# A change to a kernel

A Trainium2 kernel in raw Bass. Each change is traced through the code before it is run; then its result is given, and at the end why.

## The inputs

From the reference program:

~~~python
D_MODEL = 1024
BATCH = 1
SEQ = 512
DEPTH = 1
HEAD_DIM = 64
ATTN_GROUPS = ((128, 1), (512, 4), (2048, 16))
HEADS_PER_GROUP = 4
N_ATTN_HEADS = HEADS_PER_GROUP * len(ATTN_GROUPS)
ATTN_WIDTH = N_ATTN_HEADS * HEAD_DIM
BLK = 128
ROPE_THETA = 10000.0
SGU_CHUNK = 128
SGU_GROUPS = 12
SGU_GROUP_DIM = 64
SGU_WIDTH = SGU_GROUPS * SGU_GROUP_DIM
IN_WIDTH = 3 * ATTN_WIDTH + 2 * SGU_WIDTH + 2 * D_MODEL
SPLITS = (ATTN_WIDTH, 2 * ATTN_WIDTH, 3 * ATTN_WIDTH, 3 * ATTN_WIDTH + 2 * SGU_WIDTH, 3 * ATTN_WIDTH + 2 * SGU_WIDTH + D_MODEL)
N_EXPERTS = 32
TOP_K = 4
D_EXPERT = D_MODEL
SWIGLU_LIMIT = 7.0
SWIGLU_ALPHA = 1.702
MOE_BLOCK = 128
EPS = 1e-6
NEG_INF = -1e30
kernel_name = "hybrid_dilated_attn_sgu_moe"
_drawn_inputs = setup_inputs
def setup_inputs(seed: int = 0) -> dict:
    key = jax.random.key(seed)
    ks = jax.random.split(key, 20)
    f32 = jnp.float32
    nrm = lambda k, shape, scale: jax.random.normal(k, shape, f32) * scale
    x = jax.random.normal(ks[0], (BATCH, SEQ, D_MODEL), f32)
    offset = jax.random.randint(ks[1], (BATCH, 1), 0, 1024, dtype=jnp.int32)
    positions = offset + jnp.arange(SEQ, dtype=jnp.int32)[None, :]
    return {
        "x": x,
        "positions": positions,
        "norm1_g": 1.0 + nrm(ks[2], (DEPTH, D_MODEL), 0.02),
        "w_in": nrm(ks[3], (DEPTH, D_MODEL, IN_WIDTH), D_MODEL ** -0.5),
        "q_norm_g": 1.0 + nrm(ks[4], (DEPTH, HEAD_DIM), 0.02),
        "k_norm_g": 1.0 + nrm(ks[5], (DEPTH, HEAD_DIM), 0.02),
        "sgu_ln_g": 1.0 + nrm(ks[6], (DEPTH, SGU_WIDTH), 0.02),
        "sgu_ln_b": nrm(ks[7], (DEPTH, SGU_WIDTH), 0.02),
        "w_spatial": nrm(ks[8], (DEPTH, SGU_GROUPS, SGU_CHUNK, SGU_CHUNK), SGU_CHUNK ** -0.5),
        "b_spatial": 1.0 + nrm(ks[9], (DEPTH, SGU_GROUPS, SGU_CHUNK), 0.1),
        "w_branch_a": nrm(ks[10], (DEPTH, ATTN_WIDTH, D_MODEL), ATTN_WIDTH ** -0.5),
        "w_branch_b": nrm(ks[11], (DEPTH, SGU_WIDTH, D_MODEL), SGU_WIDTH ** -0.5),
        "w_out": nrm(ks[12], (DEPTH, D_MODEL, D_MODEL), D_MODEL ** -0.5),
        "norm2_g": 1.0 + nrm(ks[13], (DEPTH, D_MODEL), 0.02),
        "w_router": nrm(ks[14], (DEPTH, D_MODEL, N_EXPERTS), D_MODEL ** -0.5),
        "b_router": nrm(ks[15], (DEPTH, N_EXPERTS), 0.01),
        "w_gate_up": nrm(ks[16], (DEPTH, N_EXPERTS, D_MODEL, 2 * D_EXPERT), D_MODEL ** -0.5),
        "b_gate_up": nrm(ks[17], (DEPTH, N_EXPERTS, 2 * D_EXPERT), 0.01),
        "w_down": nrm(ks[18], (DEPTH, N_EXPERTS, D_EXPERT, D_MODEL), D_EXPERT ** -0.5),
        "b_down": nrm(ks[19], (DEPTH, N_EXPERTS, D_MODEL), 0.01),
    }
def setup_inputs(seed=0):
    import zlib
    import numpy as np
    out = dict(_drawn_inputs(seed))
    spreads = {}
    factors = {'q_norm_g': 5.157, 'k_norm_g': 7.281, 'b_gate_up': 8.0, 'b_down': 8.0, 'sgu_ln_b': 3.037}
    for name, (base, spread) in spreads.items():
        noise = np.random.default_rng([zlib.crc32(name.encode()), seed]).standard_normal(out[name].shape)
        drawn = base * np.exp(spread * noise) if base else spread * noise
        out[name] = __import__('jax').numpy.asarray(drawn.astype(out[name].dtype))
    for name, factor in factors.items():
        out[name] = (out[name] * factor).astype(out[name].dtype)
    return out
~~~

## The kernel

This version passes the check below. Parts that the changes do not touch are left out, as marked.

~~~python
from contextlib import ExitStack
import numpy as np
import concourse.bass as bass
from concourse import mybir
P = 128
F32 = mybir.dt.float32
F32R = mybir.dt.float32r
I32 = mybir.dt.int32
U32 = mybir.dt.uint32
ALU = mybir.AluOpType
ACT = mybir.ActivationFunctionType
AX_X = mybir.AxisListType.X
WIDTHS = (64, 96, 128)
# ... lines 14 to 30 left out
    def __init__(self, eng, sem, before=0):
        self.eng, self.sem, self.before, self.n = eng, sem, before, 0
# ... lines 33 to 36 left out
def hybrid_layer(nc, x, positions, norm1_g, w_in, q_norm_g, k_norm_g, sgu_ln_g, sgu_ln_b, w_spatial,
                 b_spatial, w_branch_a, w_branch_b, w_out, norm2_g, w_router, b_router, w_gate_up,
                 b_gate_up, w_down, b_down, out):
    _, T, D = x.shape
    TT = T // P
    KD = D // P
    HD = q_norm_g.shape[1]
    HALF = HD // 2
    AW = w_branch_a.shape[1]
    KA = AW // P
    HEADS = AW // HD
    GROUPS = 3
    HPG = HEADS // GROUPS
    GW = HPG * HD
    SG = w_spatial.shape[1]
    SW = SG * HD
# ... lines 53 to 56 left out
    CW = 256
    PAIRS = D // CW
# ... lines 59 to 61 left out
    SCALE = float(HD) ** -0.5
    LIMIT, ALPHA = 7.0, 1.702
    COL_V = 3 * AW + SW
    COL_U = 3 * AW
    COL_GA = 3 * AW + 2 * SW
    COL_GB = COL_GA + D
# ... lines 68 to 70 left out
    with ExitStack() as ctx:
        def sb(name, shape, dt=F32):
            return ctx.enter_context(nc.sbuf_tensor(name, shape, dt))
        def sem(name):
            return ctx.enter_context(nc.semaphore(name))
        SLOT = 2 * F
        WORK = 20480
        with ExitStack() as parts:
            def part(name, tiles, width):
                return parts.enter_context(nc.sbuf_tensor(name, [P, tiles, width], F32R))
            merged_high = part("merged_high", KD, T)
            buf_h1 = part("buf_h1", KD, CW)
            attn_high = part("attn_high", KA, T)
            buf_h2 = part("buf_h2", KD, CW)
            buf_h3 = part("buf_h3", KD, CW)
            sgu_high = part("sgu_high", KA, T)
            buf_s = [part(f"buf_s{s}", KD, CW) for s in range(4)]
            h_high = part("h_high", KD, T)
            h_low = part("h_low", KD, T)
            merged_low = part("merged_low", KD, T)
            buf_h0 = part("buf_h0", KD, CW)
            attn_low = part("attn_low", KA, T)
            sgu_low = part("sgu_low", KA, T)
        ring = sb("ring", [P, RING, SLOT])
        flat = ring[:, :, :].rearrange("p s n -> p (s n)")
        qk = flat[:, 0:2 * TT * AW].rearrange("p (k t n) -> p k t n", k=2, t=TT)
        at = 2 * TT * AW
        vtok = flat[:, at:at + TT * AW].rearrange("p (t n) -> p t n", t=TT)
        at += TT * AW
        utok = flat[:, at:at + TT * SW].rearrange("p (t n) -> p t n", t=TT)
        at += TT * SW
        ztok = flat[:, at:at + TT * SW].rearrange("p (t n) -> p t n", t=TT)
        assert at + TT * SW <= 8 * SLOT
        xr = flat[:, 0:TT * D].rearrange("p (t n) -> p t n", t=TT)
        trig = flat[:, TT * D:TT * D + 4 * 8 * HALF].rearrange("p (a u c) -> p a u c", a=4, c=HALF)
        at_h2 = KD * T + CH + KA * T
# ... lines 107 to 121 stand in the diff
        wsp_raw = work[:, o_a:o_a + SG * P].rearrange("p (g s) -> p g s", g=SG)
        bsp_raw = work[0:SG, o_a + SG * P:o_a + SG * P + P]
        lnb = work[:, o_s:o_s + 2 * SW].rearrange("p (a n) -> p a n", a=2)
        hf = work[:, o_a:o_a + TT * D].rearrange("p (t n) -> p t n", t=TT)
        hfT = work[:, o_h:o_h + KD * T].rearrange("p (k t) -> p k t", k=KD)
        xgT = work[:, o_qk:o_qk + KD * P].rearrange("p (k c) -> p k c", k=KD)
        yrow = work[:, o_qk + D:o_qk + 2 * D]
        xg_tok = work[:, o_qk + 4 * D:o_qk + 5 * D]
        gu_tok = work[:, o_qk + 2 * D:o_qk + 4 * D].rearrange("p (b n) -> p b n", b=4)
        bsum = work[:, o_h:o_h + TT * D].rearrange("p (t n) -> p t n", t=TT)
        gate = work[:, o_h:o_h + D].rearrange("p (k c) -> p k c", k=KF)
# ... lines 133 to 143 left out
        sc = sb("sc", [P, 2, 1024])
# ... lines 145 to 147 left out
        ident = sb("ident", [P, P])
        upper = sb("upper", [P, P])
        ones = sb("ones", [P, P])
        wspT = sb("wspT", [P, SG, P])
# ... lines 152 to 159 left out
        pick = sb("pick", [HPG, 2, P])
        bsp = sb("bsp", [P, SG])
# ... lines 162 to 206 left out
        bank = ctx.enter_context(nc.psum_tensor("bank", [P, 8, 512], F32))
        y_acc = nc.dram_tensor("y_acc", [T + P, D], F32, kind="Internal").ap()
        hf_rows = nc.dram_tensor("hf_rows", [T + P, D], F32, kind="Internal").ap()
        y_halves = y_acc.rearrange("t (h n) -> (t h) n", h=2)
        s_x, s_g1, s_small, s_g2, s_bdn = (
            sem("x_loaded"), sem("g1_loaded"), sem("small_loaded"), sem("g2_loaded"), sem("bdn_loaded"))
        psum_clear, trig_ready, trig_done = sem("psum_clear"), sem("trig_ready"), sem("trig_done")
# ... lines 214 to 220 stand in the diff
        dve_step, act_step, pool_step = sem("dve_step"), sem("act_step"), sem("pool_step")
        dve_moe = sem("dve_moe_step")
        rms_sum, rms_var, rms_root, xr_ready = sem("rms_sum"), sem("rms_var"), sem("rms_root"), sem("xr_ready")
        setup_t, setup_e = sem("setup_transposed"), sem("setup_evacuated")
        hT_t, hT_e = sem("hT_transposed"), sem("hT_evacuated")
        proj_done, proj_read = sem("proj_done"), sem("proj_read")
# ... lines 227 to 229 left out
        score_done, max_done, prob_done = sem("score_done"), sem("max_done"), sem("prob_done")
        pt_t, pt_e, o_done, o_read = sem("probT_done"), sem("probT_evacuated"), sem("o_done"), sem("o_read")
        ztok_ready, utok_ready, ln_var, ln_root, ln_done = (
            sem("z_gelu"), sem("u_gelu"), sem("ln_var"), sem("ln_root"), sem("ln_done"))
        ml_t, ml_e, gexp_in, gexp, wrow_ready = sem("ml_t"), sem("ml_e"), sem("gexp_in"), sem("gexp"), sem("wrow_ready")
        mix_done, mix_read = sem("mix_done"), sem("mix_read")
        spread_done, spread_read = sem("spread_done"), sem("spread_read")
        sgu_t, sgu_e = sem("sgu_transposed"), sem("sgu_evacuated")
        gate_done, gate_read, y_done, y_read = sem("gate_done"), sem("gate_read"), sem("branch_done"), sem("branch_read")
        part_b, merged = sem("part_b"), sem("merged")
# ... lines 240 to 278 left out
        CONSTS = 5
# ... lines 280 to 286 left out
        def heads(ap, width):
            return ap[:, 0:HPG * width].rearrange("p (h w) -> p h w", h=HPG)
# ... lines 289 to 292 left out
        def chunk_src(n):
            if n < 9:
                return w_in, n * CW, KD
            if n < 12:
                return w_in, COL_V + (n - 9) * CW, KD
            if n < 15:
# ... lines 299 to 310 stand in the diff
        def high_at(n):
            return n % 3 if n < 9 else (n - 9) % 2 if n < 15 else 3 + (n - 15) % 4
        def k_tiles(n):
# ... lines 314 to 316 left out
        def low(n):
            return low_mem[raw_at(n)][:, 0:k_tiles(n), :]
        def high(n):
            return high_mem[high_at(n)][:, 0:k_tiles(n), :]
        def chunk_used(n):
            if n < 15:
                return proj_done, TT * (n + 1)
            if n < 15 + 4 * PAIRS:
                i, part = divmod(n - 15, 4)
                return (gate_done, y_done)[part // 2], 4 * i + 2 * (part % 2) + 2
            return out_done, OUT_ORDER.index((TT - 1, n - 15 - 4 * PAIRS)) + 1
        chunk_turn = [sum(raw_at(m) == raw_at(n) for m in range(n + 1)) for n in range(CHUNKS)]
        def split_high(eng, n, loaded=None):
            eng.wait_ge(s_chunk[raw_at(n)], 16 * chunk_turn[n] if loaded is None else loaded)
            eng.copy(high(n), raw(n)).then_inc(high_made, 1)
        def split_low(eng, n, made=None):
            eng.wait_ge(high_made, n + 1 if made is None else made)
            eng.tensor_tensor(low(n), raw(n), high(n).bitcast(F32), ALU.subtract).then_inc(low_made, 1)
        @block.sync
        def _(sp):
            for t in range(TT):
                sp.dma_start(xs[:, t, :], x[0, t * P:(t + 1) * P, :]).then_inc(s_x, 16)
            last = {}
            for n in range(CHUNKS):
                w, c, k = chunk_src(n)
                at = raw_at(n)
                if at in last:
                    sp.wait_ge(*chunk_used(last[at]))
# ... lines 345 to 358 left out
            branches, outs = (y_done, 4 * PAIRS), [chunk_used(CHUNKS - PAIRS + c) for c in range(PAIRS)]
# ... lines 360 to 364 left out
            sp.wait_ge(y_read, 4 + 4 * PAIRS)
# ... lines 366 to 395 left out
        def _(pool):
            step = Steps(pool, pool_step)
            pool.sem_inc(rows_free, 1)
            pool.sem_inc(merged, 1)
            step(pool.memset(ident[:, :], 0.0))
            pool.affine_select(out=ident[:, :], in_=ident[:, :], compare_op=ALU.not_equal, fill=1.0, base=0,
                               pattern=[[-1, P]], channel_multiplier=1).then_inc(consts, 1)
# ... lines 403 to 407 left out
            ins.then_inc(consts, 1)
# ... lines 409 to 421 left out
            pool.iota(pcol[:, 1:2], pattern=[[1, 1]], base=T + 1, channel_multiplier=1,
                      allow_small_or_imprecise_dtypes=True).then_inc(consts, 1)
            step(pool.memset(pick[:, :, :], 1.0))
            pool.affine_select(out=pick[:, :, :].rearrange("p i (a d) -> p i a d", a=2),
                               in_=pick[:, :, :].rearrange("p i (a d) -> p i a d", a=2),
                               compare_op=ALU.is_equal, fill=0.0, base=0,
                               pattern=[[-1, 2], [-2, 2], [0, HD]], channel_multiplier=1).then_inc(consts, 1)
# ... lines 429 to 431 left out
            pool.affine_select(out=wsp_raw, in_=wsp_raw, compare_op=ALU.is_ge, fill=0.0, base=0,
                               pattern=[[0, SG], [-1, P]], channel_multiplier=1).then_inc(consts, 1)
            split_low(pool, 2)
            for kind in range(2):
                for n in range(3 * kind + 3, 3 * kind + 6):
                    split_low(pool, n)
                for t in range(TT):
                    pool.wait_ge(scaled, kind * TT + t + 1)
                    v = qk[:, kind, t, :].rearrange("p (h d) -> p h d", d=HD)
                    pool.tensor_tensor(v, v, qkg[:, kind, :].unsqueeze(1).to_broadcast([P, HEADS, HD]),
                                       ALU.mult).then_inc(gained, 1)
            for n in range(9, 15):
                split_low(pool, n)
            for t in range(TT):
# ... lines 446 to 456 stand in the diff
                    pool.tensor_tensor(m, m, pt[:, jj * T:jj * T + T], ALU.add).then_inc(merged, 1)
                for jj in range(2):
                    pool.wait_ge(merged_split, 2 * i + jj + 1)
                    m = mergedT[:, bass.ds(2 * i + jj, 1), :].rearrange("p a t -> p (a t)")
# ... lines 461 to 467 stand in the diff
                      allow_small_or_imprecise_dtypes=True)
            pool.iota(slots_twice, pattern=[[0, 2], [1, HW]], base=0, channel_multiplier=0,
                      allow_small_or_imprecise_dtypes=True)
# ... lines 471 to 474 left out
            def gather(cls):
                rows = slice(0, WIDTHS[cls])
                pool.indirect_dma_start(xg_tok[rows, :], None, hf_rows,
                                        bass.IndirectOffsetOnAxis(ap=idx_next[rows, 0:1], axis=0)
# ... lines 479 to 482 left out
            pool.sem_inc(gather_turn, 1)
# ... lines 484 to 487 left out
            with pool.Fori(0, items) as i:
# ... lines 489 to 491 left out
                pool.sem_inc(gather_turn, 1)
# ... lines 493 to 495 left out
                pool.sem_inc(add_turn, 1)
# ... lines 497 to 504 left out
                pool.sem_inc(rows_free, 1)
        @block.scalar
        def _(ae):
            ae.sem_inc(yrow_ready, 1)
            ae.dma_start(g1[:, :], norm1_g[0].rearrange("(k p) -> p k", p=P),
                         allow_slow_non_contiguous=True).then_inc(s_g1, 16)
            for dst, src in smalls:
                ae.dma_start(dst, src, allow_slow_non_contiguous=True).then_inc(s_small, 16)
# ... lines 513 to 521 left out
            for k in range(KD):
                ae.wait_ge(hT_t, k + 1)
                ae.activation(h_high[:, k, :], bank[:, k % 4, :], ACT.Copy, scale=g1[:, k:k + 1]).then_inc(hT_high, 1)
            ae.sem_inc(proj_read, 2)
            for kind in range(3):
                for g in range(GROUPS):
                    for t in range(TT):
                        n = kind * 12 + g * TT + t
                        ae.wait_ge(proj_done, n + 1)
                        dst = (qk[:, kind] if kind < 2 else vtok)[:, t, g * GW:(g + 1) * GW]
                        ae.copy(dst, bank[:, n % 2, 0:CW]).then_inc(proj_read, 1)
# ... lines 533 to 538 left out
                if kind < 2:
                    ae.wait_ge(proj_read, 2 + 12 * (kind + 1))
                    for t in range(TT):
# ... lines 542 to 544 left out
                        ae.activation(sc[:, m % 2, 0:AW], qk[:, kind, t, :], ACT.Square).then_inc(sq_done, 1)
                    ae.wait_ge(hvar, kind + 1)
                    ae.activation(hss[:, kind], hss[:, kind], ACT.Sqrt).then_inc(hroot, 1)
            for b in range(SETUP):
                ae.wait_ge(setup_t, b + 1)
                src = bank[:, 4 + b % 4, :]
# ... lines 551 to 565 left out
            for s in range(SLOTS):
                if s < 12:
                    ae.wait_ge(pair_t, s + 1)
                    g, r = divmod(s, 4)
                    ae.copy(qkT[:, (r // 2) * KA + 2 * g + r % 2, :], bank[:, 6, :]).then_inc(pair_e, 1)
                if s < 24:
                    ae.wait_ge(proj_done, 36 + s + 1)
                    c, t = divmod(s, TT)
                    dst = ztok if c < 3 else utok
                    ae.copy(dst[:, t, (c % 3) * CW:(c % 3 + 1) * CW], bank[:, s % 2, 0:CW]).then_inc(proj_read, 1)
                    if t == 1 and 0 < c < 5:
                        split_high(ae, 10 + c)
                if s % 2 == 1 and 5 <= s < 29:
                    exps((s - 5) // 2)
                if s == 12 or s == 24:
                    half, ready = (ztok, ztok_ready) if s == 12 else (utok, utok_ready)
# ... lines 582 to 628 stand in the diff
                    ae.wait_ge(y_read, 4 + 4 * PAIRS)
                else:
                    ae.wait_ge(rms2_sum, t)
# ... lines 632 to 648 left out
            ae.activation(ge, ge, ACT.Exp).then_inc(topexp, 1)
            ae.wait_ge(gatesT_t, 1)
            ae.copy(gatesT, bank[0:E, 7, :]).then_inc(gatesT_e, 1)
            for t in range(TT):
                ae.wait_ge(bsum_done, t + 1)
                b = 2 * (t % 2)
                ae.copy(bsum[:, t, :], bank[:, b:b + 2, :].rearrange("p a n -> p (a n)")).then_inc(bsum_read, 1)
# ... lines 656 to 663 left out
            with ae.Fori(0, items) as i:
                cls = ae.value_load(meta_i[0:1, bass.ds(i + 2 * MI, 1)], min_val=0, max_val=2)
                def gates_part(N):
                    for h in range(2):
                        ae.wait_ge(gu_done, 2 * i + h + 1)
                        ae.copy(gu_tok[:, h, :], bank[:, h, :]).then_inc(gu_out_a, 1)
                        ae.wait_ge(gated, 2 * i + h + 1)
                        ae.activation(sg[:, 4 * h:4 * h + 4, 0:N], gate[:, 4 * h:4 * h + 4, 0:N], ACT.Sigmoid,
                                      scale=ALPHA).then_inc(sig_done, 1)
# ... lines 673 to 675 left out
                def scale_rows(dst, src):
# ... lines 677 to 679 left out
                    ae.activation(dst, src, ACT.Copy, scale=slot_now[:, 1:2]).then_inc(yrow_ready, 1)
# ... lines 681 to 685 left out
        def _(ve):
# ... lines 687 to 691 left out
            ve.tensor_scalar(rs[:, :], ss[:, :], 1.0 / D, EPS, ALU.mult, ALU.add).then_inc(rms_var, 1)
            ve.wait_ge(rms_root, 1)
            step(ve.reciprocal(rs[:, :], rs[:, :]))
            for t in range(TT):
                ve.tensor_scalar(xr[:, t, :], xs[:, t, :], rs[:, t:t + 1], None, ALU.mult).then_inc(xr_ready, 1)
# ... lines 697 to 701 left out
            ve.wait_ge(consts, 3)
# ... lines 703 to 705 left out
            ve.wait_ge(consts, 2)
# ... lines 707 to 711 left out
            for which, dst in ((0, trig[:, 2]), (1, trig[:, 3])):
# ... lines 713 to 715 left out
                src = ang
                for part in TWO_PI:
                    step(ve.scalar_tensor_tensor(out=dst, in0=n_t, scalar=-part, in1=src, op0=ALU.mult, op1=ALU.add))
                    src = dst
                step(ve.tensor_scalar(dst, dst, 0.5 * float(np.pi) * which, PI_IN, ALU.add, ALU.min))
                step(ve.tensor_scalar(dst, dst, -PI_IN, None, ALU.max))
            ve.sem_inc(trig_ready, 1)
            ve.wait_ge(trig_done, 2)
            for kind in range(2):
# ... lines 725 to 733 left out
                ve.tensor_scalar(hss[:, kind], hss[:, kind], 1.0 / HD, EPS, ALU.mult, ALU.add).then_inc(hvar, 1)
                ve.wait_ge(hroot, kind + 1)
                step(ve.reciprocal(hss[:, kind], hss[:, kind]))
                for t in range(TT):
                    ve.tensor_tensor(q4(t), q4(t), hss[:, kind, t, :].unsqueeze(2).to_broadcast([P, HEADS, HD]),
                                     ALU.mult).then_inc(scaled, 1)
                for t in range(TT):
# ... lines 741 to 753 left out
                    ve.sem_inc(roped, 1)
            def mask_max(u):
                W = unit_width(u)
                ve.wait_ge(score_done, u + 1)
# ... lines 758 to 762 left out
                step(ve.tensor_reduce(mstat[:, u, :], heads(sc[:, u % 2, :], W), AX_X, ALU.max))
                ve.tensor_scalar(nmstat[:, u, :], mstat[:, u, :], -SCALE, None, ALU.mult).then_inc(max_done, 1)
            def read_pt(u):
                ve.wait_ge(pt_t, u + 1)
                ve.wait_ge(o_done, u)
                n = HPG * unit_width(u)
                ve.tensor_copy(pt[:, 0:n], bank[:, 4:6, :].rearrange("p a n -> p (a n)")[:, 0:n]).then_inc(pt_e, 1)
            def read_o(u):
                g, j = divmod(u, 4)
                ve.wait_ge(o_done, u + 1)
# ... lines 773 to 778 stand in the diff
                if s % 2 == 1 and 7 <= s < 31:
# ... lines 780 to 785 stand in the diff
                        ve.bn_stats(bn[:, t, 0, :], ztok[:, t, 0:SW // 2])
                        step(ve.bn_stats(bn[:, t, 1, :], ztok[:, t, SW // 2:SW]))
                        step(ve.bn_aggr(mv[:, t, :], bn[:, t, :, :]))
                        ve.tensor_scalar(mv[:, t, 1:2], mv[:, t, 1:2], EPS, None, ALU.add).then_inc(ln_var, 1)
                if s == 18:
                    ve.wait_ge(ln_root, 1)
                    step(ve.reciprocal(mv[:, :, 1], mv[:, :, 1]))
# ... lines 793 to 844 stand in the diff
                ve.wait_ge(out_done, n + 1)
                v = xs[:, t, c * CW:(c + 1) * CW]
                ve.tensor_tensor(v, v, bank[:, n % 2, 0:CW], ALU.add).then_inc(out_read, 1)
            def norm_var(t):
                ve.wait_ge(rms2_sum, t + 1)
                ve.tensor_scalar(rs[:, t:t + 1], ss[:, t:t + 1], 1.0 / D, EPS, ALU.mult, ALU.add).then_inc(rms2_var, 1)
            def norm_hf(t):
                ve.wait_ge(rms2_root, t + 1)
                step(ve.reciprocal(rs[:, t:t + 1], rs[:, t:t + 1]))
                ve.scalar_tensor_tensor(out=hf[:, t, :], in0=xs[:, t, :], scalar=rs[:, t:t + 1], in1=g2b,
                                        op0=ALU.mult, op1=ALU.mult).then_inc(hf_ready, 1)
            norms = {x1_at[0] + 2: (norm_var, 0), x1_at[0] + 3: (norm_hf, 0), x1_at[0] + 4: (norm_var, 1),
                     x1_at[0] + 5: (norm_hf, 1), x1_at[2] + 1: (norm_var, 2), x1_at[2] + 2: (norm_hf, 2)}
            for n in range(len(OUT_ORDER)):
# ... lines 859 to 861 left out
                if n in norms:
                    part, t = norms[n]
# ... lines 864 to 874 left out
            ve.tensor_tensor(ge, top[:, :, 0:TOPK], top[:, :, 0:1].to_broadcast([P, TT, TOPK]),
                             ALU.subtract).then_inc(topd, 1)
# ... lines 877 to 950 left out
            with ve.Fori(0, items) as i:
# ... lines 952 to 967 left out
                def add_bias(dst, b, cls, bias):
                    src = bank[:, b, :].rearrange("p (k c) -> p k c", k=4)
                    if cls == 0:
                        b, src = 3, bank[:, 2 + b % 2, :].rearrange("p (k a c) -> p k a c", k=4, a=2)[:, :, b // 2, :]
# ... lines 972 to 976 left out
                    if b == 1:
                        rest = slice(0, 3, 2)
                        split = "p k (c w) -> p k c w"
# ... lines 980 to 997 left out
                def experts_part(cls):
                    step_v.n = n_steps
                    if cls == 0:
                        ve.scalar_tensor_tensor(out=idx[:, :], in0=row_f, scalar=2.0, in1=pcol[:, 2:3],
                                                op0=ALU.mult, op1=ALU.add).then_inc(now_ready, 1)
                        ve.sem_inc(gu_out_b, 2)
# ... lines 1004 to 1013 left out
        def _(pe):
            pe.wait_ge(psum_clear, 1)
            pe.wait_ge(consts, 1)
# ... lines 1017 to 1024 left out
            def three_passes(out_ap, high_a, low_a, high_b, low_b, first, last):
                pe.matmul(out_ap, high_a, high_b, start=first, stop=False)
                pe.matmul(out_ap, high_a, low_b, start=False, stop=False)
                return pe.matmul(out_ap, low_a, high_b, start=False, stop=last)
            def project(out_bank, group, t, n):
                wh, wl = high(n), low(n)
# ... lines 1031 to 1035 left out
            with pe.Fori(0, 3) as kind:
                for g in range(GROUPS):
                    pe.wait_ge(low_made, 3 * kind + g + 1)
                    for t in range(TT):
                        n = g * TT + t
                        pe.wait_ge(proj_read, 12 * kind + n + 1)
                        project(n % 2, g, t, g).then_inc(proj_done, 1)
            pe.wait_ge(consts, CONSTS)
            pe.wait_ge(s_small, 16 * SMALL)
            for b in range(SETUP):
                if b >= 4:
                    pe.wait_ge(setup_e, b - 3)
                for a in range(4):
                    dst = bank[:, 4 + b % 4, :]
# ... lines 1050 to 1068 left out
            def scores(u):
# ... lines 1070 to 1079 left out
                ins.then_inc(score_done, 1)
            def transpose_p(u):
# ... lines 1082 to 1084 left out
                dst = bank[:, 4:6, :].rearrange("p a n -> p (a n)")
# ... lines 1086 to 1102 left out
            for s in range(SLOTS):
                if s < 24:
                    c, t = divmod(s, TT)
                    if t == 0:
                        pe.wait_ge(low_made, 9 + c + 1)
                    pe.wait_ge(proj_read, 36 + s + 1)
# ... lines 1109 to 1112 left out
                if s % 2 == 1 and 5 <= s < 29:
                    scores((s - 5) // 2)
                if s % 2 == 1 and 7 <= s < 31:
# ... lines 1116 to 1165 stand in the diff
                pe.wait_ge(low_made, m + 1)
                if n >= 2:
                    pe.wait_ge(out_read, n - 1)
# ... lines 1169 to 1175 stand in the diff
            def transpose_hf(t):
                pe.wait_ge(hf_ready, t + 1)
                if t >= 2:
                    pe.wait_ge(hf_e, t - 1)
                for k in range(KD):
                    ins = pe.transpose(bank[:, 2 + 4 * (t % 2) + k // 4, (k % 4) * P:(k % 4 + 1) * P],
                                       hf[:, t, k * P:(k + 1) * P], ident[:, :])
# ... lines 1183 to 1190 left out
            for n in range(len(OUT_ORDER)):
                out_product(n)
                if n in router:
                    part, t = router[n]
# ... lines 1195 to 1340 left out
~~~

## The check

Each version is built for the chip and then run in the instruction-level simulator with its race detector on. The run must end, and the outputs must be finite and agree with the reference within bounds. A version can fail by a data race, a semaphore race, a deadlock, NaN or inf, wrong values, a read of memory that it has not written, or a refusal by the build. The simulator fills memory that was never written with NaN and refuses most reads of bytes that still belong to an earlier tile.

## Change 1, to the kernel above

~~~diff
--- before.py
+++ after.py
@@ -107,15 +107,13 @@
         raw_mem = [flat[:, (8 + s) * SLOT:(9 + s) * SLOT] for s in range(4)] + [flat[:, at_h2:at_h2 + CH]]
         low_mem = buf_s + [buf_h2]
         high_mem = [buf_s[2], buf_s[3], buf_h3, buf_h0, buf_h1, buf_h2, buf_h3]
-        mlrow = flat[0:HPG, 0:6 * T].rearrange("p (a g t) -> p a g t", a=2, g=GROUPS)
-        wrow = flat[0:HPG, 6 * T:9 * T].rearrange("p (g t) -> p g t", g=GROUPS)
-        mrow = flat[0:HPG, 9 * T:10 * T]
-        drow = flat[0:HPG, 10 * T:11 * T]
         work = sb("work", [P, WORK])
         o_x, o_h, o_qk, o_a, o_s = 0, 4096, 8192, 14336, 17408
         xs = work[:, o_x:o_x + TT * D].rearrange("p (t n) -> p t n", t=TT)
         qkT = work[:, o_qk:o_qk + 12 * T].rearrange("p (k t) -> p k t", k=12)
         mergedT = work[:, o_qk:o_qk + KD * T].rearrange("p (k t) -> p k t", k=KD)
+        rows = work[0:HPG, o_qk:o_qk + 8 * T].rearrange("p (r t) -> p r t", t=T)
+        mrows, lrows, mrow, drow = rows[:, 0:GROUPS], rows[:, GROUPS:2 * GROUPS], rows[:, 6], rows[:, 7]
         attnT = work[:, o_a:o_a + KA * T].rearrange("p (k t) -> p k t", k=KA)
         bias_raw = work[0:E, o_qk:o_qk + 2 * F]
         bdn = work[0:E, o_qk + (KD * T) + D:o_qk + (KD * T) + 2 * D]
@@ -214,7 +212,7 @@
         consts2, ln_scaled = sem("moe_consts_made"), sem("ln_scaled")
         s_chunk = [sem(f"chunk_loaded{s}") for s in range(5)]
         high_made, low_made = sem("chunk_high_made"), sem("chunk_low_made")
-        attn_rest = sem("attn_low")
+        attn_rest, last_split, last_rest, last_merged = sem("attn_low"), sem("last_merged_high"), sem("last_merged_low"), sem("last_merged")
         hT_high, attn_split, sgu_split, merged_split, merged_rest = (
             sem("hT_high"), sem("attn_high"), sem("sgu_high"), sem("merged_high"), sem("merged_low"))
         consts = sem("consts_made")
@@ -299,12 +297,14 @@
                 return w_in, COL_U + (n - 12) * CW, KD
             if n < 15 + 4 * PAIRS:
                 i, s = divmod(n - 15, 4)
-                w, c, k = [(w_in, COL_GA, KD), (w_in, COL_GB, KD), (w_branch_a, 0, KA), (w_branch_b, 0, KA)][s]
+                w, c, k = [(w_in, COL_GB, KD), (w_in, COL_GA, KD), (w_branch_b, 0, KA), (w_branch_a, 0, KA)][s]
                 return w, c + i * CW, k
             return w_out, (n - 15 - 4 * PAIRS) * CW, KD
         CHUNKS = 15 + 5 * PAIRS
         OUT_ORDER = [(t, c) for t in (0, 1) for c in range(PAIRS - 1)] + [(0, PAIRS - 1), (1, PAIRS - 1)]
         OUT_ORDER += [(t, c) for t in (2, 3) for c in range(PAIRS)]
+        BANK_OF = (0, 1, 2, 3, 6, 7)
+        SPREAD_BANK = (2, 3, 6, 7, 2, 3)
         x1_at = [OUT_ORDER.index((t, PAIRS - 1)) for t in range(TT)]
         def raw_at(n):
             return (0, 1, 4)[n % 3] if n < 9 else (n - 9) % 2 if n < 15 else (n - 15) % 4
@@ -446,11 +446,15 @@
                 pool.wait_ge(ln_scaled, t + 1)
                 step(pool.tensor_tensor(ztok[:, t, :], ztok[:, t, :], lnb[:, 0, :], ALU.mult))
                 pool.tensor_tensor(ztok[:, t, :], ztok[:, t, :], lnb[:, 1, :], ALU.add).then_inc(ln_done, 1)
-            split_low(pool, 15)
-            split_low(pool, 16)
-            with pool.Fori(0, PAIRS) as i:
-                for part in (2, 3, 0, 1):
-                    split_low(pool, 15 + part, 4 * i + 16 + part + (4 if part < 2 else 0))
+            for n in range(15, 19):
+                split_low(pool, n)
+            for k in range(KA):
+                pool.wait_ge(attn_split, k + 1)
+                pool.tensor_tensor(attn_low[:, k, :], attnT[:, k, :], attn_high[:, k, :].bitcast(F32),
+                                   ALU.subtract).then_inc(attn_rest, 1)
+            with pool.Fori(0, PAIRS - 1) as i:
+                for part in range(3):
+                    split_low(pool, 19 + part, 4 * i + 20 + part)
                 for jj in range(2):
                     pool.wait_ge(part_b, 2 * i + jj + 1)
                     m = mergedT[:, bass.ds(2 * i + jj, 1), :].rearrange("p a t -> p (a t)")
@@ -461,7 +465,8 @@
                     m_high = merged_high[:, bass.ds(2 * i + jj, 1), :].rearrange("p a t -> p (a t)")
                     m_low = merged_low[:, bass.ds(2 * i + jj, 1), :].rearrange("p a t -> p (a t)")
                     pool.tensor_tensor(m_low, m, m_high.bitcast(F32), ALU.subtract).then_inc(merged_rest, 1)
-            for n in (17 + 4 * PAIRS, 18 + 4 * PAIRS):
+                split_low(pool, 22, 4 * i + 23)
+            for n in range(15 + 4 * PAIRS, CHUNKS):
                 split_low(pool, n)
             pool.wait_ge(out_done, 1)
             pool.iota(slots_iota, pattern=[[1, T]], base=0, channel_multiplier=0,
@@ -582,47 +587,60 @@
                     ae.wait_ge(proj_read, 2 + 36 + s)
                     for t in range(TT):
                         ae.activation(half[:, t, :], half[:, t, :], ACT.Gelu).then_inc(ready, 1)
+                if s == 29:
+                    ae.wait_ge(score_done, 12)
+                    split_high(ae, 15)
+                if s == 30:
+                    split_high(ae, 16)
                 if s == 16:
                     ae.wait_ge(ln_var, TT)
                     ae.activation(mv[:, :, 1], mv[:, :, 1], ACT.Sqrt).then_inc(ln_root, 1)
             for a in range(2):
                 for g in range(GROUPS):
                     ae.wait_ge(ml_t, 3 * a + g + 1)
-                    src, dst = bank[0:HPG, 2 + 3 * a + g, :], mlrow[:, a, g, :]
+                    src, dst = bank[0:HPG, 2 + 3 * a + g, :], rows[:, 3 * a + g]
                     if g > 0:
                         dst = dst.rearrange("p (m s) -> p s m", s=4)
                         src = src.rearrange("p (s m) -> p s m", s=4)
                     ae.copy(dst, src).then_inc(ml_e, 1)
-            ae.wait_ge(score_done, 12)
-            split_high(ae, 15)
-            ae.wait_ge(gexp_in, 1)
-            ae.activation(wrow, wrow, ACT.Exp, scale=SCALE).then_inc(gexp, 1)
             for k in range(KA):
                 ae.wait_ge(sgu_t, k + 1)
-                ae.copy(sgu_high[:, k, :], bank[:, 2 + k, :]).then_inc(sgu_split, 1)
-            split_high(ae, 16)
+                ae.copy(sgu_high[:, k, :], bank[:, BANK_OF[k], :]).then_inc(sgu_split, 1)
+            split_high(ae, 17)
+            split_high(ae, 18)
+            ae.wait_ge(gexp_in, 1)
+            ae.activation(mrows, mrows, ACT.Exp, scale=SCALE).then_inc(gexp, 1)
+            def gate_sigmoid(n, part, jj):
+                ae.wait_ge(gate_done, n + 1)
+                ae.activation(sc[:, part, jj * T:jj * T + T], bank[:, 4 * jj + part, :], ACT.Sigmoid).then_inc(gate_read, 1)
+            for n in range(4):
+                gate_sigmoid(n, n // 2, n % 2)
             for k in range(KA):
                 ae.wait_ge(spread_read, k + 1)
                 ae.copy(attn_high[:, k, :], attnT[:, k, :]).then_inc(attn_split, 1)
-            ae.sem_inc(gate_read, 4)
-            with ae.Fori(0, PAIRS) as i:
-                for ab in range(2):
-                    for jj in range(2):
-                        n = 4 * i + 2 * ab + jj
-                        ae.wait_ge(gate_done, n + 1)
-                        ae.wait_ge(y_read, n + 1)
-                        ae.activation(sc[:, ab, jj * T:jj * T + T], bank[:, 4 * jj + ab, :],
-                                      ACT.Sigmoid).then_inc(gate_read, 1)
-                        part = 2 + jj if ab == 0 else jj
-                        turns = chunk_turn[15 + part] + (1 if ab else 0)
-                        split_high(ae, 15 + part, 16 * (i + turns))
+            def split_pair(i, split, done):
+                def chunk(part):
+                    if done is merged:
+                        split_high(ae, 19 + part, 16 * (i + chunk_turn[19 + part]))
+                    else:
+                        split_high(ae, 15 + 4 * PAIRS + part)
+                chunk(0)
+                chunk(1)
+                chunk(2)
                 for jj in range(2):
-                    ae.wait_ge(merged, 2 * i + jj + 2)
+                    ae.wait_ge(done, 2 * i + jj + 2 if done is merged else jj + 1)
                     m = mergedT[:, bass.ds(2 * i + jj, 1), :].rearrange("p a t -> p (a t)")
                     m_high = merged_high[:, bass.ds(2 * i + jj, 1), :].rearrange("p a t -> p (a t)")
-                    ae.copy(m_high, m).then_inc(merged_split, 1)
-            for n in (17 + 4 * PAIRS, 18 + 4 * PAIRS):
-                split_high(ae, n)
+                    ae.copy(m_high, m).then_inc(split, 1)
+                chunk(3)
+            with ae.Fori(0, PAIRS - 1) as i:
+                split_pair(i, merged_split, merged)
+                for part in range(2):
+                    for jj in range(2):
+                        n = 4 * i + 4 + 2 * part + jj
+                        ae.wait_ge(y_read, n + 1)
+                        gate_sigmoid(n, part, jj)
+            split_pair(PAIRS - 1, last_split, last_merged)
             def norm_square(t):
                 ae.wait_ge(out_read, x1_at[t] + 1)
                 if t == 0:
@@ -773,6 +791,11 @@
                 for i in range(2):
                     ins = ve.tensor_copy(order_cols(attnT[:, 2 * g + i, :], g, j), bank[:, 7, i * P:(i + 1) * P])
                 ins.then_inc(o_read, 1)
+            def mix(g):
+                ve.wait_ge(mix_done, g + 1)
+                u_g = utok[:, :, g * HD:(g + 1) * HD]
+                ve.scalar_tensor_tensor(out=u_g, in0=bank[:, g % 2, 0:TT * HD].rearrange("p (t d) -> p t d", t=TT),
+                                        scalar=bsp[:, g:g + 1], in1=u_g, op0=ALU.add, op1=ALU.mult).then_inc(mix_read, 1)
             for s in range(SLOTS):
                 if s % 2 == 1 and 5 <= s < 29:
                     mask_max((s - 5) // 2)
@@ -780,6 +803,11 @@
                     read_pt((s - 7) // 2)
                 if s % 2 == 0 and 8 <= s < 31:
                     read_o((s - 8) // 2)
+                if s >= 25:
+                    if s == 25:
+                        ve.wait_ge(utok_ready, TT)
+                    for g in (2 * s - 50, 2 * s - 49):
+                        mix(g)
                 if s == 14:
                     for t in range(TT):
                         ve.wait_ge(ztok_ready, t + 1)
@@ -793,52 +821,52 @@
                     for t in range(TT):
                         ve.tensor_scalar(ztok[:, t, :], ztok[:, t, :], mv[:, t, 0:1], mv[:, t, 1:2],
                                          ALU.subtract, ALU.mult).then_inc(ln_scaled, 1)
-            ve.wait_ge(utok_ready, TT)
-            for g in range(SG):
-                ve.wait_ge(mix_done, g + 1)
-                u_g = utok[:, :, g * HD:(g + 1) * HD]
-                ve.scalar_tensor_tensor(out=u_g, in0=bank[:, g % 2, 0:TT * HD].rearrange("p (t d) -> p t d", t=TT),
-                                        scalar=bsp[:, g:g + 1], in1=u_g, op0=ALU.add, op1=ALU.mult).then_inc(mix_read, 1)
+            for k in range(KA):
+                ve.wait_ge(sgu_split, k + 1)
+                ve.tensor_tensor(sgu_low[:, k, :], bank[:, BANK_OF[k], :], sgu_high[:, k, :].bitcast(F32),
+                                 ALU.subtract).then_inc(sgu_e, 1)
             ve.wait_ge(ml_e, 6)
-            mr, lr = mlrow[:, 0], mlrow[:, 1]
-            step(ve.tensor_tensor(mrow, mr[:, 0, :], mr[:, 1, :], ALU.max))
-            step(ve.tensor_tensor(mrow, mrow, mr[:, 2, :], ALU.max))
-            ve.tensor_tensor(wrow, mr, mrow.unsqueeze(1).to_broadcast([HPG, GROUPS, T]), ALU.subtract).then_inc(gexp_in, 1)
+            step(ve.tensor_tensor(mrow, mrows[:, 0, :], mrows[:, 1, :], ALU.max))
+            step(ve.tensor_tensor(mrow, mrow, mrows[:, 2, :], ALU.max))
+            ve.tensor_tensor(mrows, mrows, mrow.unsqueeze(1).to_broadcast([HPG, GROUPS, T]), ALU.subtract).then_inc(gexp_in, 1)
             ve.wait_ge(gexp, 1)
-            step(ve.tensor_tensor(lr, lr, wrow, ALU.mult))
-            step(ve.tensor_tensor(drow, lr[:, 0, :], lr[:, 1, :], ALU.add))
-            step(ve.tensor_tensor(drow, drow, lr[:, 2, :], ALU.add))
+            step(ve.tensor_tensor(lrows, lrows, mrows, ALU.mult))
+            step(ve.tensor_tensor(drow, lrows[:, 0, :], lrows[:, 1, :], ALU.add))
+            step(ve.tensor_tensor(drow, drow, lrows[:, 2, :], ALU.add))
             step(ve.reciprocal(drow, drow))
-            ve.tensor_tensor(wrow, wrow, drow.unsqueeze(1).to_broadcast([HPG, GROUPS, T]), ALU.mult).then_inc(wrow_ready, 1)
+            ve.tensor_tensor(mrows, mrows, drow.unsqueeze(1).to_broadcast([HPG, GROUPS, T]), ALU.mult).then_inc(wrow_ready, 1)
             for k in range(KA):
                 ve.wait_ge(spread_done, k + 1)
-                ve.tensor_tensor(attnT[:, k, :], attnT[:, k, :], bank[:, 2 + k, :], ALU.mult).then_inc(spread_read, 1)
+                ve.tensor_tensor(attnT[:, k, :], attnT[:, k, :], bank[:, SPREAD_BANK[k], :], ALU.mult).then_inc(spread_read, 1)
             ve.sem_inc(y_read, 4)
-            for k in range(KA):
-                ve.wait_ge(sgu_split, k + 1)
-                ve.tensor_tensor(sgu_low[:, k, :], bank[:, 2 + k, :], sgu_high[:, k, :].bitcast(F32),
-                                 ALU.subtract).then_inc(sgu_e, 1)
-            for k in range(KA):
-                ve.wait_ge(attn_split, k + 1)
-                ins = ve.tensor_tensor(attn_low[:, k, :], attnT[:, k, :], attn_high[:, k, :].bitcast(F32), ALU.subtract)
-            ins.then_inc(attn_rest, 1)
-            with ve.Fori(0, PAIRS) as i:
+            def merge_pair(i, last):
                 for ab in range(2):
                     for jj in range(2):
                         n = 4 * i + 2 * ab + jj
                         ve.wait_ge(y_done, n + 1)
-                        ve.wait_ge(gate_read, n + 1 + 4)
+                        ve.wait_ge(gate_read, n + 1)
+                        m = mergedT[:, bass.ds(2 * i + jj, 1), :].rearrange("p a t -> p (a t)")
                         if ab == 0:
-                            dst = mergedT[:, bass.ds(2 * i + jj, 1), :].rearrange("p a t -> p (a t)")
+                            dst = m
                         else:
                             dst = pt[:, jj * T:jj * T + T]
                             ve.wait_ge(merged, 2 * i + 1)
-                        step_ins = ve.tensor_tensor(dst, bank[:, 4 * jj + 2 + ab, :], sc[:, ab, jj * T:jj * T + T],
-                                                    ALU.mult)
-                        step_ins.then_inc(y_read, 1)
+                        ve.tensor_tensor(dst, bank[:, 4 * jj + 2 + ab, :], sc[:, ab, jj * T:jj * T + T],
+                                         ALU.mult).then_inc(y_read, 1)
                         if ab == 1:
                             ve.wait_ge(y_read, n + 1 + 4)
-                            ve.sem_inc(part_b, 1)
+                            if last:
+                                ve.tensor_tensor(m, m, dst, ALU.add).then_inc(last_merged, 1)
+                            else:
+                                ve.sem_inc(part_b, 1)
+            with ve.Fori(0, PAIRS - 1) as i:
+                merge_pair(i, False)
+            merge_pair(PAIRS - 1, True)
+            for jj in range(2):
+                ve.wait_ge(last_split, jj + 1)
+                k = 2 * (PAIRS - 1) + jj
+                ve.tensor_tensor(merged_low[:, k, :], mergedT[:, k, :], merged_high[:, k, :].bitcast(F32),
+                                 ALU.subtract).then_inc(last_rest, 1)
             ve.wait_ge(s_x, 16 * 2 * TT)
             def add_out(n):
                 t, c = OUT_ORDER[n]
@@ -1116,50 +1144,65 @@
                     transpose_p((s - 7) // 2)
                 if s % 2 == 0 and 8 <= s < 31:
                     weighted((s - 8) // 2)
+                if s >= 25:
+                    if s == 25:
+                        pe.wait_ge(ln_done, TT)
+                        pe.wait_ge(proj_read, 62)
+                    for g in (2 * s - 50, 2 * s - 49):
+                        if g >= 2:
+                            pe.wait_ge(mix_read, g - 1)
+                        pe.matmul(bank[:, g % 2, 0:TT * HD].rearrange("p (t d) -> p t d", t=TT), wspT[:, g, :],
+                                  ztok[:, :, g * HD:(g + 1) * HD], start=True, stop=True).then_inc(mix_done, 1)
             pe.wait_ge(o_read, 12)
             for a, stat in enumerate((mstat, lstat)):
                 for g in range(GROUPS):
                     for j in range(4):
                         ins = pe.transpose(bank[0:HPG, 2 + 3 * a + g, j * P:(j + 1) * P], stat[:, 4 * g + j, :], ident[:, :])
                     ins.then_inc(ml_t, 1)
-            pe.wait_ge(ln_done, TT)
-            pe.wait_ge(proj_read, 62)
-            for g in range(SG):
-                if g >= 2:
-                    pe.wait_ge(mix_read, g - 1)
-                pe.matmul(bank[:, g % 2, 0:TT * HD].rearrange("p (t d) -> p t d", t=TT), wspT[:, g, :],
-                          ztok[:, :, g * HD:(g + 1) * HD], start=True, stop=True).then_inc(mix_done, 1)
-            pe.wait_ge(ml_e, 6)
-            pe.wait_ge(wrow_ready, 1)
-            pe.wait_ge(consts, CONSTS)
-            for k in range(KA):
-                g, i = divmod(k, 2)
-                pe.matmul(bank[:, 2 + k, :], pick[:, i, :], wrow[:, g, :], start=True, stop=True).then_inc(spread_done, 1)
             pe.wait_ge(mix_read, SG)
             for k in range(KA):
-                pe.wait_ge(spread_read, k + 1)
+                if k >= 2:
+                    pe.wait_ge(ml_e, BANK_OF[k] - 1)
                 for t in range(TT):
-                    ins = pe.transpose(bank[:, 2 + k, t * P:(t + 1) * P], utok[:, t, k * P:(k + 1) * P], ident[:, :])
+                    ins = pe.transpose(bank[:, BANK_OF[k], t * P:(t + 1) * P], utok[:, t, k * P:(k + 1) * P], ident[:, :])
                 ins.then_inc(sgu_t, 1)
-            pe.wait_ge(sgu_e, KA)
-            with pe.Fori(0, PAIRS) as i:
-                for part in range(4):
-                    wh, wl = high(15 + part), low(15 + part)
-                    pe.wait_ge(low_made, 4 * i + 16 + part)
-                    if part == 2:
-                        pe.wait_ge(attn_rest, 1)
+            def part_product(i, part, jj, free, count):
+                wh, wl = high(15 + part), low(15 + part)
+                pe.wait_ge(low_made, 4 * i + 16 + part)
+                xh, xl, kt = ((h_high, h_low, KD) if part < 2 else (sgu_high, sgu_low, KA) if part == 2 else
+                              (attn_high, attn_low, KA))
+                pe.wait_ge(free, count)
+                cols = slice(jj * P, (jj + 1) * P)
+                for k in range(kt):
+                    ins = three_passes(bank[:, 4 * jj + part, :], wh[:, k, cols], wl[:, k, cols],
+                                       xh[:, k, :], xl[:, k, :], k == 0, k == kt - 1)
+                ins.then_inc(gate_done if part < 2 else y_done, 1)
+            part_product(0, 0, 0, sgu_e, 1)
+            part_product(0, 0, 1, ml_e, 6)
+            part_product(0, 1, 0, sgu_e, 2)
+            part_product(0, 1, 1, sgu_e, KA)
+            pe.wait_ge(wrow_ready, 1)
+            for k in range(KA):
+                if k >= 4:
+                    pe.wait_ge(spread_read, k - 3)
+                g, i = divmod(k, 2)
+                pe.matmul(bank[:, SPREAD_BANK[k], :], pick[:, i, :], mrows[:, g, :], start=True, stop=True
+                          ).then_inc(spread_done, 1)
+            pe.wait_ge(spread_read, KA)
+            def branches(i):
+                for part in (2, 3):
+                    if part == 3:
+                        pe.wait_ge(attn_rest, KA)
                     for jj in range(2):
-                        free = gate_read if part < 2 else y_read
-                        xh, xl, kt = ((h_high, h_low, KD) if part < 2 else (attn_high, attn_low, KA) if part == 2 else
-                                      (sgu_high, sgu_low, KA))
-                        pe.wait_ge(free, 4 * i + 2 * (part % 2) + jj + 1)
-                        cols = slice(jj * P, (jj + 1) * P)
-                        for k in range(kt):
-                            ins = three_passes(bank[:, 4 * jj + part, :], wh[:, k, cols], wl[:, k, cols],
-                                               xh[:, k, :], xl[:, k, :], k == 0, k == kt - 1)
-                        ins.then_inc(gate_done if part < 2 else y_done, 1)
+                        part_product(i, part, jj, y_read, 4 * i + 2 * (part - 2) + jj + 1)
+            with pe.Fori(0, PAIRS - 1) as i:
+                branches(i)
+                for part in range(2):
+                    for jj in range(2):
+                        part_product(i + 1, part, jj, gate_read, 4 * i + 2 * part + jj + 1)
+            branches(PAIRS - 1)
             pe.wait_ge(merged_rest, 2 * PAIRS - 2)
-            pe.wait_ge(gate_read, 4 + 4 * PAIRS)
+            pe.wait_ge(gate_read, 4 * PAIRS)
             def out_product(n):
                 t, c = OUT_ORDER[n]
                 m = 15 + 4 * PAIRS + c
@@ -1169,7 +1212,7 @@
                 tokens = slice(t * P, (t + 1) * P)
                 for k in range(KD):
                     if n == 0 and k == KD - 2:
-                        pe.wait_ge(merged_rest, 2 * PAIRS)
+                        pe.wait_ge(last_rest, 2)
                     ins = three_passes(bank[:, n % 2, 0:CW], merged_high[:, k, tokens], merged_low[:, k, tokens],
                                        high(m)[:, k, :], low(m)[:, k, :], k == 0, k == KD - 1)
                 ins.then_inc(out_done, 1)
~~~

### Trace

1. Hunks in order.
- Softmax rows leave `flat[0:HPG, 0:11*T]` for `rows` in `work` at `o_qk`.
- New semaphores: `last_split`, `last_rest`, `last_merged`.
- `chunk_src`: each pair is now GB, GA, branch_b, branch_a. `BANK_OF` and `SPREAD_BANK` are added.
- Pool: lows 15 to 18 first, `attn_low`, loop of PAIRS-1, lows 31 to 34.
- Scalar: highs 15 and 16 at slots 29 and 30, sgu copies by `BANK_OF`, four peeled sigmoids, `split_pair`.
- Vector: `mix` in slots 25 to 30, sgu lows before the softmax rows, `merge_pair`, last lows.
- Tensor: mixes in slots, sgu transposes, peeled gates, spread, `branches`.

2. Sizes. D=1024, CW=256, so PAIRS=4, KD=8, KA=6, T=512, CHUNKS=35, and w_out is chunks 31 to 34. In flat floats, from the allocation order: merged_high 0, buf_h1 4096, attn_high 6144, buf_h2 9216, buf_h3 11264, sgu_high 13312, buf_s 16384 to 24576, merged_low 32768, buf_h0 36864, attn_low 38912, sgu_low 41984. Token data: qk 0 to 6144, vtok to 9216, utok to 12288, ztok to 15360.

3. Does `rows` clash? It takes 8192 to 12288 of `work` on 4 partitions, over qkT and mergedT. The ml copies wait `ml_t`, issued after `pe.wait_ge(o_read, 12)`, so the score reads of qkT are over. The first mergedT write follows `y_done`, which follows all spread matmuls on the in-order tensor queue. All six ml copies write rows 0 to 5; mrow and drow are written before being read.

4. Mix in slots. g=2s-50 gives 0,1 at s=25 and 10,11 at s=30. SLOTS is in a left-out line; the guards `s < 31` fit 31. Banks 0 and 1 were the projection's; `proj_read` reaches 2+36+24=62 at s=23, and the tensor engine waits 62. g=2 waits `mix_read` 1, g=11 waits 10. At s=25 Vector does mask_max(10), read_pt(9), then `utok_ready`, which Scalar gave at s=24. Tensor issues scores(10) and transpose_p(9) before mix 0. At s=26 weighted(9) needs read_pt(9), ahead of Vector's mix(0). No cycle. Scores cannot be in banks 0 and 1, since from s=5 to 23 they ran beside projections there.

5. Early high splits. Chunk 15 goes to buf_h0, outside the token data. Chunk 16 goes to buf_h1, over qk; Scalar has passed `pair_t` 12, and the old rows that lay there have moved. Their loads need proj_done 56 and 60, reached by s=23. Highs 17 and 18 cover utok and ztok; Scalar has waited `sgu_t` 6, after both the transposes and the mixes. sgu_high over ztok is closed the same way. The first load into raw slot 2 depends on left-out lines, but its chunk number and size are unchanged.

6. Sgu transposes. k=0,1 use banks 0,1 after `mix_read` 12. k=2 waits ml_e 1 (bank 2), k=3 waits 2 (bank 3), k=4 waits 5 (bank 6), k=5 waits 6 (bank 7). ml_e counts banks 2 to 7 in order, so each matches. Vector reads each bank only after `sgu_split`, so the two readers never share a bank at once; the Trainium skill's PSUM page makes that collision an error.

7. First gates. Bank 0 waits sgu_e 1, bank 4 waits ml_e 6, bank 1 waits sgu_e 2, bank 5 waits sgu_e 6. Spread banks 2,3,6,7 are free by sgu_e 6; k=4 waits spread_read 1 and k=5 waits 2. CONSTS was awaited earlier on the tensor queue, so dropping the second wait loses nothing. `pick` and `mrows` both start at partition 0 with 4 rows: a legal matmul.

8. Do Scalar, Vector and Tensor lock here? Scalar: sgu copies, highs 17 and 18, `gexp_in`, Exp, then gate_done 1 to 4. Tensor gives those before waiting `wrow_ready`. They need low_made 16 and 17, which Pool makes from highs 15 and 16. Vector reaches gexp_in after its sgu lows. Spread follows, then attn_high, then attn_low on Pool, then part 3 at attn_rest 6. The order is acyclic.

9. Counts in the loop. `gate_read` starts at 0 and gains one per gate. Tensor's gate for pair 1 waits 1 to 4, pair 3 waits 9 to 12; each names the same bank's last read. `y_read` is 4 ahead: branches(1) part 2 waits 5, which is pair 0, n=0. Sigmoid n=4 waits y_read 5, the read of sc[0,0]; n=15 waits 16, n=11's read. The final gate_read wait is 16 and the total is 4+12=16.

10. Chunks. Scalar at i=0 splits 19,20,21, waits merged 2 and 3, then splits 22. Loads for these wait gate_done 2, gate_done 4, y_done 2 and y_done 4. Those need only pair 0 products. Pool takes 19,20,21, both merges, then 22. Tensor's next gates want low_made 20 and 21, then branches want 22 and 23. At i=2 the last is chunk 30, high_made 31. The high buffer is safe because the new load waited for chunk n-4's use. Turns: `i + chunk_turn[19 + part]` equals the turn of 19+part+4i.

11. The last pair. merged starts at 1 and reaches 7; Vector waits 7 before rewriting pt. The add for tile 6 waits y_read 14+1+4=19, covering its own pt write and the earlier m write, so the same-engine read after write that the Trainium skill's VectorE page warns about is held. Scalar waits last_merged 1 and 2, after highs 31 to 33; chunk 33's load needs y_done 14, independent of Vector's later work. Vector then waits last_split. Tensor waits merged_rest 6, and last_rest 2 at k=6.

12. Reuse afterwards. hf overlies attnT, which Pool now reads. Vector's hf write comes after out_done, and out_done follows attn_rest 6 through the tensor queue. Pool's iotas wait out_done 1, behind last_rest. Ring loads use y_done 16, still the last branch increment. Possible further waits on gate_read or attn_rest in left-out lines cannot be seen.

13. Values. Part 0 is GB and part 2 is sgu with branch_b; part 1 is GA and part 3 attention with branch_a. Vector pairs bank 4*jj+2+ab with sc[ab], so the products match and only the sum's order changes. If `k_tiles` goes by position, 8,8,6,6 still holds.

14. Weighing. No fault follows from the printed lines. The riskiest new access is the early write of chunk 16's high over qk and the old row area, closed by Scalar's passed `pair_t` waits and by `rows` in `work`. Next is `mrows` under mergedT, closed by `ve.wait_ge(y_done, n + 1)`. The forecast is a pass, with the doubt in unseen waits.

Verdict before the run: it passes the check (chance of passing: 85 in 100).

### Result

The version passed the check.

## Why change 1 passed

A near version failed with a data race:

~~~text
PsumBankConflict: PSUM bank conflict (core 0): PE WRITE(bank) and the earlier DVE READ(bank) both use PSUM bank 2, partitions 0-31, and nothing orders them: the earlier instruction is DVE instruction #266 and engine PE is only synchronized with DVE instructions through #263.
Prior Instruction I-1787 : DVE TensorTensor wait:S[spread_done]>=5 out=[dt.float32@work_set+16384:[[20480, 128], [1, 512]]] in=[dt.float32@work_set+16384:[[20480, 128], [1, 512]], dt.float32@bank_set+1024:[[4096, 128], [1, 512]]] op=AluOpType.mult  update:S[spread_read]++1
[cut]
~~~

From that version to this one:

~~~diff
--- before.py
+++ after.py
@@ -621,5 +621,8 @@
             def split_pair(i, split, done):
                 def chunk(part):
-                    split_high(ae, 19 + part, 16 * (i + chunk_turn[19 + part]))
+                    if done is merged:
+                        split_high(ae, 19 + part, 16 * (i + chunk_turn[19 + part]))
+                    else:
+                        split_high(ae, 15 + 4 * PAIRS + part)
                 chunk(0)
                 chunk(1)
@@ -1186,4 +1189,5 @@
                 pe.matmul(bank[:, SPREAD_BANK[k], :], pick[:, i, :], mrows[:, g, :], start=True, stop=True
                           ).then_inc(spread_done, 1)
+            pe.wait_ge(spread_read, KA)
             def branches(i):
                 for part in (2, 3):
~~~

The tightest place is the handoff of bank 2 from the spread to the branch products. SPREAD_BANK puts k=0 and k=4 in bank 2. `branches(0)` begins with part 2, jj 0, also bank 2, and its own wait is `y_read` 1. That count is met by `ve.sem_inc(y_read, 4)`, an increment attached to no multiply. The Trainium skill's PSUM page says that an increment on a sequencer instruction is no completion signal, while one attached to the engine instruction is. The line that holds is `pe.wait_ge(spread_read, KA)`: all six multiplies carry `.then_inc(spread_read, 1)`.

The near version lacked that line. Its message names the DVE multiply with `spread_done` >= 5, SBUF offset 16384 = 14336 + 4*512 and PSUM offset 1024 = 2*512, so k=4 in bank 2. PE was synchronized only through #263. If #266 is k=4 and the multiplies are numbered in a row, #263 is k=1, matching the spread's last wait, `spread_read` 2 at k=5. The PE instruction is not printed; it is likely the first branch product. The message shows that the checker took no order from `y_read`.

On a chip. No chip run of this version is shown, and a pass in the simulator leaves that open.

The trace in hindsight. The forecast was right, but the trace never closed the handoff that decides the case. Step 7 follows `spread_read` only to 1 and 2, and step 9 tests `y_read` from `branches(1)` on. Neither tests `branches(0)`, whose `y_read` waits 1 to 4 are met by the bare increment, nor quotes `pe.wait_ge(spread_read, KA)`. Step 14 ranks other accesses as riskiest. Step 4 inferred SLOTS, and steps 5 and 12 left the first slot 2 load and further waits to unseen lines; the pass settles these for the simulator only.

To carry over. When a PSUM bank passes to a new matmul and its wait can be met by a bare `sem_inc` that pre-fills a count, check that something else, such as a wait on an increment attached to the bank's last reader, orders the matmul after that reader.
